# A change to a kernel

A Trainium2 kernel in raw Bass. Each change is traced through the code before it is run; then its result is given, and at the end why.

## The inputs

From the reference program:

~~~python
D_MODEL = 1024
BATCH = 1
SEQ = 256
DEPTH = 1
CTX_LEN = 256
GRID_W = 64
EPS = 1e-6
HG_HEADS = 4
HG_DK = 128
HG_DV = 128
HG_KDIM = HG_HEADS * HG_DK
HG_WIDTH = HG_HEADS * HG_DV
CHUNK = 32
HY_WIDTH = 512
HY_SHORT = 3
HY_EMB = 33
HY_FILTER_HIDDEN = 64
HY_FILTER_SCALE = 0.05
HY_DECAY_TARGET = 1e-2
HY_FAST_PCT = 0.3
HY_SLOW_PCT = 1.5
SPLIT_POINTS = (HG_KDIM, 2 * HG_KDIM, 3 * HG_KDIM, 3 * HG_KDIM + HG_WIDTH,
                3 * HG_KDIM + 2 * HG_WIDTH, 3 * HG_KDIM + 2 * HG_WIDTH + 3 * HY_WIDTH)
IN_WIDTH = 3 * HG_KDIM + 2 * HG_WIDTH + 3 * HY_WIDTH + 2 * D_MODEL
N_GROUPS = 4
EXPERTS_PER_GROUP = 8
TOP_K = 2
D_EXPERT = 512
F32 = jnp.float32
DEPTH_2 = 2
N_EVEN = (DEPTH_2 + 1) // 2
N_ODD = DEPTH_2 // 2
M_HEADS = 4
M_HEAD_DIM = D_MODEL // M_HEADS
M_WIDTH = M_HEADS * M_HEAD_DIM
M_CHUNK = 128
M_CONV = 3
P_WINDOWS = (2, 4, 8, 16)
P_GROUPS = len(P_WINDOWS)
P_GROUP_DIM = D_MODEL // P_GROUPS
P_WIDTH = P_GROUPS * P_GROUP_DIM
N_GATE = 4 * M_HEADS
def setup_inputs(seed=0):
    out = dict(first_inputs(seed))
    for name, value in second_inputs(seed + 1).items():
        if name != "x":
            out[name + "_2"] = value
    return out
def setup_inputs(seed=0):
    import zlib
    import numpy as np
    out = dict(_drawn_inputs(seed))
    spreads = {}
    factors = {'ctx': 7.865,
     'c_ctx': 8.0,
     'ada_b': 2.954,
     'norm1_g': 3.154,
     'hgrn_lb': 4.976,
     'hgrn_norm_g': 6.464,
     'hy_conv_b': 8.0,
     'hy_filt_b1': 3.851,
     'hy_filt_freq1': 5.291,
     'hy_filt_freq2': 6.272,
     'moe_router_g_b': 8.0,
     'moe_router_e_b': 4.723,
     'b_mod_2': 2.702,
     'g_pre_2': 3.625,
     'g_post_2': 6.809,
     'ab_mnorm_2': 8.0,
     'ab_pool_scale_2': 8.0,
     'c_sink_2': 64.0}
    for name, (base, spread) in spreads.items():
        noise = np.random.default_rng([zlib.crc32(name.encode()), seed]).standard_normal(out[name].shape)
        drawn = base * np.exp(spread * noise) if base else spread * noise
        out[name] = __import__('jax').numpy.asarray(drawn.astype(out[name].dtype))
    for name, factor in factors.items():
        out[name] = (out[name] * factor).astype(out[name].dtype)
    return out
~~~

## The kernel

This version passes the check below. Parts that the changes do not touch are left out, as marked.

~~~python
from contextlib import ExitStack
import numpy as np
import concourse.bass as bass
from concourse import mybir
F32 = mybir.dt.float32
I32 = mybir.dt.int32
ALU = mybir.AluOpType
ACT = mybir.ActivationFunctionType
AXX = mybir.AxisListType.X
P = 128
D = 1024
DT = D // P
# ... lines 13 to 21 left out
NX = NG * NE
N_WIDE = 8
# ... lines 24 to 172 left out
def build(nc, d, out):
    ctx = ExitStack()
    with ctx:
# ... lines 176 to 192 left out
        ring = sb("ring", [P, RING, SLOT])
# ... lines 194 to 1461 left out
        def mlstm_dve(dve, chain, m, h):
# ... lines 1463 to 1470 left out
            V.sem_inc(d_out, 1)
# ... lines 1472 to 1475 left out
            V.sem_inc(d_out, 1)
            a_seen()
            yield
            for step in range(2):
                for dr in range(2):
# ... lines 1481 to 1490 left out
                    V.sem_inc(d_out, 1)
# ... lines 1492 to 1502 left out
                    if m.has_update(step):
                        for j in range(2):
# ... lines 1505 to 1514 left out
                            V.sem_inc(d_out, 1)
# ... lines 1516 to 1539 left out
        def heads_dve(dve, m, hp):
            for hl in range(2):
# ... lines 1542 to 1546 left out
                nc.vector.sem_inc(d_out, 1)
# ... lines 1548 to 1616 left out
        def post_dve2(dve, chain, m):
# ... lines 1618 to 1632 left out
            V.sem_inc(d_out, 1)
            yield
        def next_dve(dve, chain, m, g, mod, at_scale):
# ... lines 1636 to 1644 left out
            nc.vector.sem_inc(d_out, 1)
# ... lines 1646 to 1719 left out
            modulate_act(act, mod1, 24, (0,))
            for n in range(4):
                act.wait_ge(hrow_mm, n + 1)
                nc.scalar.copy(hrows[:, n // 2, (n % 2) * 512:(n % 2 + 1) * 512], bank[2 + n % 2][:]).then_inc(hrow_out, 1)
            act.wait_ge(rt_x, 1)
            nc.scalar.activation(ex4, ex4, ACT.Exp).then_inc(rt_e, 1)
            head = head_act(act)
            next(head)
            act.wait_ge(rt_x, 2)
            nc.scalar.activation(r3, r3, ACT.Exp).then_inc(rt_e, 1)
            for _ in head:
                pass
        def router_dve(dve, chain):
            L = chain.link
            V = nc.vector
            coef_dve(chain, vec("n2g"), mod1, 32, (0,))
            modulate_dve(dve, (0,))
            ones_dve(mixers[0]).then_inc(pads_ready, 1)
            ck = vec("acv").rearrange("p (w n) -> p w n", w=3)[:, :, 8:16]
            nc.vector.tensor_scalar(ck, ck, MD ** -0.5, None, ALU.mult)
            dve.wait_ge(rt_mm, TT)
            for t in range(TT):
                L(V.tensor_tensor(lg[:, t, :], bank[0][:, 64 * t:64 * t + 36], router_b[:], ALU.add))
            s4, s8 = [P, TT, 4], [P, TT, 8]
            def first_max(x, shape, mx, eq, key, hot):
                L(V.tensor_reduce(mx[:, :, 0], x, AXX, ALU.max))
                L(V.tensor_tensor(eq, x, bc(mx, shape), ALU.is_equal))
                L(V.tensor_tensor(key, eq, bc(tie[:, 0:shape[2]].unsqueeze(1), shape), ALU.mult))
                L(V.tensor_reduce(r4[:, :, 0], key, AXX, ALU.max))
                L(V.tensor_tensor(hot, key, bc(r4, shape), ALU.is_equal))
            g4 = lg[:, :, 0:4]
            first_max(g4, s4, r1, eq4, key4, oh4)
            V.tensor_tensor(ex4, g4, bc(r1, s4), ALU.subtract).then_inc(rt_x, 1)
            dve.wait_ge(rt_e, 1)
            L(V.tensor_reduce(r2[:, :, 0], ex4, AXX, ALU.add))
            L(V.reciprocal(r2, r2))
            for g in range(NG):
                dst = el if g == 0 else tm8
                L(V.tensor_tensor(dst, lg[:, :, 4 + 8 * g:12 + 8 * g], bc(oh4[:, :, g:g + 1], s8), ALU.mult))
                if g:
                    L(V.tensor_tensor(el, el, tm8, ALU.add))
            first_max(el, s8, r1, eq8, key8, oh1)
            L(V.tensor_scalar(tm8, oh1, -BIG, None, ALU.mult))
            L(V.tensor_tensor(el, el, tm8, ALU.add))
            L(V.tensor_copy(r3, r1))
            first_max(el, s8, r1, eq8, key8, oh2)
            V.tensor_tensor(r3, r1, r3, ALU.subtract).then_inc(rt_x, 1)
            L(V.tensor_tensor(tm8, oh1, oh2, ALU.add))
            for g in range(NG):
                ins = V.tensor_tensor(member[:, :, g * NE:(g + 1) * NE], tm8, bc(oh4[:, :, g:g + 1], s8), ALU.mult)
            ins.then_inc(member_out, 1)
            dve.wait_ge(rt_e, 2)
            L(V.tensor_scalar(r1, r3, 1.0, None, ALU.add))
            L(V.reciprocal(r1, r1))
            L(V.tensor_tensor(r2, r2, r1, ALU.mult))
            L(V.tensor_tensor(r3, r2, r3, ALU.mult))
            L(V.tensor_tensor(oh1, oh1, bc(r2, s8), ALU.mult))
            L(V.tensor_tensor(oh2, oh2, bc(r3, s8), ALU.mult))
            L(V.tensor_tensor(oh1, oh1, oh2, ALU.add))
            for g in range(NG):
                L(V.tensor_tensor(comb[:, :, g * NE:(g + 1) * NE], oh1, bc(oh4[:, :, g:g + 1], s8), ALU.mult))
            dve.wait_ge(place_mm, 1)
            L(V.tensor_tensor(by_expert[:, :, 0:NX], bank[0][:, 0:2 * NX].rearrange("p (t e) -> p t e", e=NX), member, ALU.mult))
            L(V.tensor_copy(by_expert[:, :, NX:2 * NX], comb))
            L(V.scalar_tensor_tensor(out=key_row[:, 0:NX], in0=bank[1][:, 0:NX], scalar=float(NX), in1=slot_no[:, 0:NX], op0=ALU.mult, op1=ALU.subtract))
            V.tensor_copy(key_row[:, NX:2 * NX], key_row[:, 0:NX]).then_inc(lane_out, 1)
            dve.wait_ge(lane_mm, 1)
            both = slice(0, 2 * NX)
            L(V.tensor_copy(key_col[both, :], bank[2][both, 0:1]))
            L(V.tensor_scalar(above[both, :], key_row[both, 0:NX], key_col[both, :], None, ALU.is_gt))
            L(V.tensor_reduce(rank[both, :], above[both, :], AXX, ALU.add))
            L(V.tensor_copy(by_lane[both, :], bank[3][both, 0:T]))
            V.tensor_scalar(ranked[both, :], slot_no[both, 0:NX], rank[both, :], None, ALU.is_equal).then_inc(lane_out, 1)
            dve.wait_ge(lane_mm, 2)
            L(V.tensor_copy(ids, bank[0][:, 4 * NX:5 * NX]))
            L(V.tensor_scalar(last_col[:, 0:1], bank[0][:, 5 * NX:5 * NX + 1], float(NX * CAP_WIDE + 1), None, ALU.is_ge))
            L(V.tensor_scalar(last_col[:, 1:2], bank[0][:, 5 * NX + N_WIDE:5 * NX + N_WIDE + 1], float(NX * CAP_SLIM + 1), None, ALU.is_ge))
            V.tensor_tensor(over, last_col[:, 0:1], last_col[:, 1:2], ALU.max).then_inc(ids_out, 1)
            L(V.tensor_scalar(place.rearrange("p t e -> p (t e)"), bank[0][:, 0:2 * NX], -1.0, None, ALU.add))
            L(V.tensor_copy(comb_s.rearrange("p t e -> p (t e)"), bank[1][:, 0:2 * NX]))
# ... lines 1800 to 1806 stand in the diff
        gath = ar.take(DT, P)
        pick = ar.take(TT, P)
        pick_w = ar.take(TT, P)
        pick_t = ar.take(TT, P)
        psig = ar.take(512)
        phid = ar.take(512)
        phid_t = ar.take(4, P)
        py = ar.take(D)
        m_experts = ar.mark()
        extra = work[:, WORK - 2 * HALF:WORK].rearrange("p (s w) -> p s w", w=HALF)
        half_slot = [ring[:, s, i * HALF:(i + 1) * HALF] for s in moe_slots for i in range(2)] + [extra[:, i, :] for i in range(2)]
        step_in = [sem(f"step_in{i}") for i in range(4)]
        step_used = sem("step_used")
        load_at, filled_to = [], []
        for p, (_, experts) in enumerate(PASSES):
            for i in range(6):
                load_at.append(load_at[-1] + PASSES[(6 * p + i - 1) // 6][1] if load_at else 0)
                filled_to.append(16 * experts + (filled_to[-4] if len(filled_to) >= 4 else 0))
        gate_mm, up_mm, down_mm, silu_out, hid_out = sem("gate_mm"), sem("up_mm"), sem("down_mm"), sem("silu_out"), sem("hid_out")
        gath_mm, phid_mm, pick_mm, scat_mm = sem("gath_mm"), sem("phid_mm"), sem("pick_mm"), sem("scat_mm")
        acc_add = sem("acc_add")
        gath_out, phid_t_out, pick_t_out, py_out = sem("gath_out"), sem("phid_t_out"), sem("pick_t_out"), sem("py_out")
        pick_ready, pick_w_ready = sem("pick_ready"), sem("pick_w_ready")
        def expert_src(w, e):
            s = w[e:e + 1] if isinstance(e, int) else w[bass.ds(e, 1), :, :]
            return s.rearrange("e p n -> p (e n)")
        def half_src(w, e, half):
            return w[bass.ds(e, 1), :, half * HALF:(half + 1) * HALF].rearrange("e p n -> p (e n)")
        def sparse_sync(sp):
            f_next = f_early()
            for p, (first, experts) in enumerate(PASSES):
                e = [sp.value_load(ids[0:1, first + i:first + i + 1], min_val=0, max_val=NX - 1) for i in range(experts)]
                for j, w in enumerate((wg, wu, wd)):
                    for half in range(2):
                        n = 6 * p + 2 * j + half
                        for i in range(experts):
                            at = load_at[n] + i
                            if at >= NHALF:
                                sp.wait_ge(step_used, step_of[at - NHALF] + 1)
                            sp.dma_start(half_slot[at % NHALF], half_src(w, e[i], half)).then_inc(step_in[n % 4], 16)
                        while f_next < N_F and f_step[f_next - NF] < n:
                            f_load(sp, f_next)
                            f_next += 1
            for i in range(f_next, N_F):
                f_load(sp, i)
        step_of = [n for n in range(6 * NPASS) for _ in range(PASSES[n // 6][1])]
        FILL_FOUR, FILL_TWO = (2, 2, 2, 2, 2, 2, 2, 2, 2), (0, 0, 0, 1, 0, 1, 0, 0, 0)
        def fill(body, p, i):
            for _ in range((FILL_FOUR if PASSES[p][1] == 4 else FILL_TWO)[i]):
                next(body, None)
        def finish(body):
            for _ in body:
                pass
        def f_src(i):
            n = next((n for n in F_AT if F_AT[n] in (i, i - 1)), None)
            if i == F_POOL:
                return f_slot[i % NF].rearrange("p (k n) -> p k n", n=MD), d["ab_pool_w_2"].rearrange("g (k p) n -> p (g k) n", p=P)
            if i == F_POOL + 1:
                return f_slot[i % NF][:, 0:NPOOL * T].rearrange("p (g t) -> p g t", t=T), d["pool_inv"]
            half = i - F_AT[n]
            w = d["ab_w_in_2"][n] if n < 14 else d["ab_w_out_2"][n - 14]
            return f_slot[i % NF], w[:, half * HALF:(half + 1) * HALF]
        def f_load(sp, i):
            if i >= NF:
                sp.wait_ge(*f_free[i - NF])
            to, src = f_src(i)
            sp.dma_start(to, src).then_inc(f_in[i % NF], 16)
        def f_early():
            return NF + next(i for i in range(N_F) if f_step[i] > 0 or i >= F_AT[K[0]])
        def moe_sync(sp):
            sp.wait_ge(stage_done, 3 * 5)
            for i in range(f_early()):
                f_load(sp, i)
            sp.wait_ge(ids_out, 1)
            v = sp.value_load(over[0:1, 0:1], min_val=0, max_val=1)
            with sp.If(v == 0):
                sparse_sync(sp)
            with sp.Else():
                sp.wait_ge(stage_done, 3 * 6)
                dense_sync(sp)
# ... lines 1887 to 1931 left out
        def sparse_pe(pe, body):
# ... lines 1933 to 1940 left out
            def project(p, b, n, at):
                experts = PASSES[p][1]
# ... lines 1943 to 1954 left out
            def down(p, n):
                experts = PASSES[p][1]
# ... lines 1957 to 1978 left out
                    fill(body, p, 7 + t)
            gather(0)
            for p in range(NPASS):
                pe.wait_ge(gath_out, 2 * p + 2)
                if p:
                    pe.wait_ge(acc_add, 4 * p)
                project(p, 0, 6 * p, 0)
                project(p, 1, 6 * p + 2, 2)
                if p < NPASS - 1:
                    gather(p + 1)
                fill(body, p, 3)
                pe.wait_ge(hid_out, p + 1)
                for f in range(4):
                    mm = nc.tensor.transpose(bank[0][:, f * P:(f + 1) * P], phid[:, f * P:(f + 1) * P], ident[:])
                mm.then_inc(phid_mm, 1)
                pe.wait_ge(pick_w_ready, 2 * p + 2)
                for t in range(TT):
                    mm = nc.tensor.transpose(bank[1][:, t * P:(t + 1) * P], pick_w[:, t, :], ident[:])
                mm.then_inc(pick_mm, 1)
                fill(body, p, 4)
                if p < NPASS - 1:
                    pe.wait_ge(gath_out, 2 * p + 4)
                pe.wait_ge(phid_t_out, p + 1)
                down(p, 6 * p + 4)
                scatter(p)
            finish(body)
        def sparse_act(act, body):
            def take_gathered(p):
                act.wait_ge(gath_mm, 2 * p + 1)
                nc.scalar.copy(gath[:, 0:4, :].rearrange("p k s -> p (k s)"), bank[2][:]).then_inc(gath_out, 1)
            take_gathered(0)
            for p in range(NPASS):
                fill(body, p, 0)
                act.wait_ge(step_used, 6 * p + 2)
                if p:
                    act.wait_ge(hid_out, p)
                nc.scalar.activation(psig, bank[0][:], ACT.Silu).then_inc(silu_out, 1)
                fill(body, p, 1)
                fill(body, p, 2)
                if p < NPASS - 1:
                    act.wait_ge(step_used, 6 * p + 4)
                    take_gathered(p + 1)
                fill(body, p, 3)
                act.wait_ge(phid_mm, p + 1)
                nc.scalar.copy(phid_t.rearrange("p f s -> p (f s)"), bank[0][:]).then_inc(phid_t_out, 1)
                fill(body, p, 4)
                fill(body, p, 5)
                act.wait_ge(step_used, 6 * p + 6)
                if p:
                    act.wait_ge(scat_mm, 4 * p)
                nc.scalar.copy(py[:, 0:512], bank[2][:]).then_inc(py_out, 1)
                for i in (6, 7, 8):
                    fill(body, p, i)
            finish(body)
        def sparse_dve(dve, body):
            def take_gathered(p):
                dve.wait_ge(gath_mm, 2 * p + 2)
                nc.vector.tensor_copy(gath[:, 4:8, :].rearrange("p k s -> p (k s)"), bank[3][:]).then_inc(gath_out, 1)
            def slots(p, x):
                first, experts = PASSES[p]
                w = P // experts
                return x.rearrange("p t (e w) -> p t e w", e=experts), [P, TT, experts, w], first, experts, w
            def make_pick(p):
                o, shape, first, experts, w = slots(p, pick)
                nc.vector.tensor_tensor(o, bc(slot_no[:, 0:w].unsqueeze(1).unsqueeze(1), shape), bc(place[:, :, first:first + experts].unsqueeze(3), shape),
                                        ALU.is_equal).then_inc(pick_ready, 1)
            def make_pick_w(p):
                o, shape, first, experts, w = slots(p, pick_w)
                i = 2 * p + 1
                nc.vector.tensor_tensor(o, bc(slot_no[:, 0:w].unsqueeze(1).unsqueeze(1), shape), bc(place[:, :, first:first + experts].unsqueeze(3), shape),
                                        ALU.is_equal).then_inc(pick_w_ready, 1)
                dve.wait_ge(pick_w_ready, i)
                nc.vector.tensor_tensor(o, o, bc(comb_s[:, :, first:first + experts].unsqueeze(3), shape), ALU.mult).then_inc(pick_w_ready, 1)
            make_pick(0)
            make_pick_w(0)
            take_gathered(0)
            make_pick(1)
            for p in range(NPASS):
                for i in (0, 1, 2):
                    fill(body, p, i)
# ... lines 2059 to 2067 stand in the diff
                nc.vector.tensor_copy(pick_t.rearrange("p t s -> p (t s)"), bank[1][:, 0:TT * P]).then_inc(pick_t_out, 1)
                if p < NPASS - 1:
                    make_pick_w(p + 1)
                if p < NPASS - 2:
                    make_pick(p + 2)
                fill(body, p, 4)
# ... lines 2074 to 2080 stand in the diff
                fill(body, p, 6)
                for t in range(TT):
                    for half in range(2):
                        n = 2 * t + half
                        a = acc[:, t, half * 512:(half + 1) * 512]
                        dve.wait_ge(scat_mm, 4 * p + n + 1)
                        if p:
                            dve.wait_ge(acc_add, 4 * p - 3 + n)
                            nc.vector.tensor_tensor(a, a, bank[half][:], ALU.add).then_inc(acc_add, 1)
                        else:
                            nc.vector.tensor_copy(a, bank[half][:]).then_inc(acc_add, 1)
                    fill(body, p, 7 + t)
            finish(body)
        ar.to(m_moe)
        hid = ar.take(2, 4, T)
        sig = ar.take(2, 2, 512)
        ar.to(m_experts)
        mixers = [Mixer(0, False)]
        assert ar.at <= WORK - 5 * HALF, ar.at - WORK + 5 * HALF
        ar.to(m_cst)
        mixers.append(Mixer(1, True))
        def head_pe(pe):
            gates_pe(pe, mixers[0])
            yield
            yield from tiles_pe(pe, mixers[0], Q[0])
        def head_act(act):
            gate_in_act(act, mixers[0])
            for pair in range(2):
                raw_act(act, mixers[0], a_take(act), pair)
                yield
        def body_pe(pe):
            m = mixers[0]
            yield from tiles_pe(pe, m, K[0])
            yield from rows_pe(pe, m, V[0])
            yield from gate_cols_pe(pe, m)
            for hp in range(2):
                if hp:
                    yield from tiles_pe(pe, m, Q[1])
                    yield from tiles_pe(pe, m, K[1])
                    yield from rows_pe(pe, m, V[1])
                yield from mlstm_pe(pe, m, 2 * hp)
                yield from mlstm_pe(pe, m, 2 * hp + 1)
                yield from rows_pe(pe, m, O[hp])
                yield from rows_pe(pe, m, Z[hp])
                yield from heads_pe(pe, m, hp)
            for c in range(2):
                yield from tiles_pe(pe, m, PU[c])
            yield
            yield from pool_pe(pe, m)
            for c in range(2):
                yield from tiles_pe(pe, m, PG[c])
            yield from out_pe(pe, m)
            yield from norm_steps_pe(pe, m)
            yield from norm_steps_pe(pe, m)
        def body_act(act, chain):
            m = mixers[0]
            gate_exp_act(act, chain, m)
            yield from tiles_act(act, m, raw_act)
            yield from va_act(act, m, 0)
            yield from gate_cols_act(act, m)
            for hp in range(2):
                if hp:
                    yield from tiles_act(act, m, raw_act)
                    yield from tiles_act(act, m, raw_act)
                    yield from va_act(act, m, 1)
                yield from mlstm_act(act, m, 2 * hp)
                yield from mlstm_act(act, m, 2 * hp + 1)
                yield from o_act(act, m, hp)
                yield from z_act(act, m, hp)
                yield
            for c in range(2):
                yield from pu_act(act, m, c)
            for g in range(NPOOL + 1):
                yield
            for c in range(2):
                yield from pg_act(act, m, c)
            yield from out_act(act, m)
            yield from post_act(act, m)
            yield from next_act(act, m, x_new, 0, mod2, 24)
        def gates_in_dve(dve, chain, m):
# ... lines 2161 to 2280 left out
        def dense_dve(dve):
# ... lines 2282 to 2307 left out
            nc.vector.sem_inc(moe_ring_free, 2)
# ... lines 2309 to 2639 left out
        def _(sp):
# ... lines 2641 to 2645 left out
            last_use["experts"] = (moe_ring_free, 1)
            last_use["experts' last"] = (moe_ring_free, 2)
# ... lines 2648 to 2665 left out
~~~

## The check

Each version is built for the chip and then run in the instruction-level simulator with its race detector on. The run must end, and the outputs must be finite and agree with the reference within bounds. A version can fail by a data race, a semaphore race, a deadlock, NaN or inf, wrong values, a read of memory that it has not written, or a refusal by the build. The simulator fills memory that was never written with NaN and refuses most reads of bytes that still belong to an earlier tile.

## Change 1, to the kernel above

~~~diff
--- before.py
+++ after.py
@@ -1800,7 +1800,7 @@
         ar.to(m_moe)
         moe_ring_free = sem("moe_ring_free")
         wg, wu, wd = d["moe_w_gate"], d["moe_w_up"], d["moe_w_down"]
-        PASSES = [(N_WIDE + 4 * i, 4) for i in range((NX - N_WIDE) // 4)] + [(2 * i, 2) for i in range(N_WIDE // 2)]
+        PASSES = [(2 * i, 2) for i in range(N_WIDE // 2)] + [(N_WIDE + 4 * i, 4) for i in range((NX - N_WIDE) // 4)]
         NPASS = len(PASSES)
         HALF = SLOT // 2
         NHALF = 8
@@ -2059,9 +2059,7 @@
                 dve.wait_ge(step_used, 6 * p + 4)
                 dve.wait_ge(silu_out, p + 1)
                 nc.vector.tensor_tensor(phid, psig, bank[1][:], ALU.mult).then_inc(hid_out, 1)
-                if p == NPASS - 1:
-                    nc.vector.sem_inc(moe_ring_free, 1)
-                else:
+                if p < NPASS - 1:
                     take_gathered(p + 1)
                 fill(body, p, 3)
                 dve.wait_ge(pick_mm, p + 1)
@@ -2074,7 +2072,7 @@
                 fill(body, p, 5)
                 dve.wait_ge(step_used, 6 * p + 6)
                 if p == NPASS - 1:
-                    nc.vector.sem_inc(moe_ring_free, 1)
+                    nc.vector.sem_inc(moe_ring_free, 2)
                 if p:
                     dve.wait_ge(scat_mm, 4 * p)
                 nc.vector.tensor_copy(py[:, 512:1024], bank[3][:]).then_inc(py_out, 1)
~~~

### Trace

1. Hunks, in order.
 - `PASSES` now lists `(0,2),(2,2),(4,2),(6,2)` first, then the four-expert entries. It drives `load_at`, `filled_to`, `step_of`, `slots`, `fill`, the half slots, `step_in`, `step_used` and the columns of `pick` and `pick_w`.
 - In `sparse_dve`, the last pass no longer increments `moe_ring_free` after `hid_out`. `take_gathered(p + 1)` keeps its guard in inverted form.
 - The later `sem_inc(moe_ring_free, 1)`, after `step_used >= 6 * p + 6`, becomes an increment of 2.

2. Do the passes still cover every expert? `by_expert[:, :, NX:2 * NX]` and the four groups of eight give NX = 32. The new list covers 0 to 7 in four passes and 8 to 31 in six, so NPASS stays 10. Each rank keeps its width: `w = P // experts` is 64 for 0 to 7 and 32 for the others, as before. The capacity tests behind `over` therefore still describe the same experts. Only the summation order into `acc` changes.

3. Does the load numbering survive the 2-to-4 boundary?
 - First trips: `load_at` is 0, 2, 4, 6, 8, 10.
 - At n=23 it is 46. At n=24 the increment is `PASSES[23 // 6][1]` = 2, giving 48. At n=25 it is `PASSES[4][1]` = 4, giving 52.
 - At the last, n=59, it is 48 + 35*4 = 188, with loads 188 to 191.
 - `step_of` has 24*2 + 36*4 = 192 entries, so it matches.

4. Can a half slot be overwritten while PE reads it? Load 8 (n=4) waits for `step_used >= step_of[0] + 1` = 1. Loads 48 to 51 (n=24) wait for steps 20, 20, 21, 21 to be used. Loads 52 to 55 wait for 22, 22, 23, 23. Load 56 (n=26) waits for step 24. Load 191 waits for `step_of[183]` = 57. Every reuse names the previous tenant of `at % 8`.

5. Can two steps sharing `step_in[n % 4]` mix their DMA increments? The Trainium skill's DMA page warns that increments of in-flight DMAs on one semaphore can fill each other's count.
 - With two experts, step n+4 begins at load 2n+8 and waits for `step_of[2n]` = n to be used, so step n's data was already consumed.
 - Across the boundary n=24 waits for step 20, and n=25 waits for 22, which is past 21.
 - With four experts the distance is only two steps, which is stricter.
 - Counts: `filled_to[0]` = 32, `filled_to[20]` = 192, `filled_to[24]` = 256, and `filled_to[59]` = 6*32 + 9*64 = 768. These equal the increments issued.

6. Is the lost early release safe? The old final pass used two half slots per step. Its two down steps held four, leaving four free after `hid_out`. The new final pass puts four in step 58 and four in step 59, so loads 184 to 191 fill all eight. An increment after `hid_out` would have been premature, and the diff drops it. The remaining increment stands after `dve.wait_ge(step_used, 6 * p + 6)`, which is 60 at p=9. By then both down steps have been used. The waits `(moe_ring_free, 1)` and `(moe_ring_free, 2)` are both met there, and the total still equals the dense path's `sem_inc(moe_ring_free, 2)`.

7. Could the later release form a cycle? `sparse_sync` waits only on `step_used` and, through `f_load`, `f_free`. It issues all remaining `f_load`s before returning. The body's streamed weights in `f_slot` thus do not wait for `moe_ring_free` on the printed lines. `finish(body)` follows the increment.

8. Do the prefetches cross the width change? `make_pick(p + 2)` and `make_pick_w(p + 1)` take their own pass's `slots`. At p=2 `make_pick(4)` writes `[P, TT, 4, 32]`, and at p=3 `make_pick_w(4)` does the same. Both fill TT*128 columns, the range of the two-expert view. The waits `2 * p + 2`, `4 * p` and `6 * p + 4` count passes and tiles, not experts. `phid` is full width on both sides.

9. What of the body's schedule? `FILL_TWO` gives two steps per pass and `FILL_FOUR` eighteen. The old order advanced 108 steps and then 8; the new one 8 and then 108, still 116 in all. All engines select the table by the same `PASSES[p][1]`, so printed fills stay paired. After 8 steps the four-expert pairs start on an even step again.

10. Can SP block on `f_free` too early? `while ... f_step[f_next - NF] < n` is right only if `f_step` follows the new fill positions. A table fixed to the old order would place `f_load` too early and could stall the expert loads behind it. The definition of `f_step` is left out, so this cannot be decided. The printed neighbours (`load_at`, `filled_to`, `step_of`, `fill`) all derive from `PASSES`.

11. Weighing: no fault appears on printed lines. The riskiest access is the next user's write into the expert half slots. It is closed by the increment of 2 behind `dve.wait_ge(step_used, 6 * p + 6)`. The residual risk is a deadlock through the unseen `f_step`. The forecast is a pass.

Verdict before the run: it passes the check (chance of passing: 75 in 100).

### Result

The version passed the check. It also gave the right result on a Trainium2 chip.

## Why change 1 passed

A near version failed with a data race:

~~~text
RaceCondition: Single-core race (core 0)
WRITE(ring) without proper synchronization with prior op READ(ring) which is PE instruction #3319, but this WRITE is only synchronized with PE instructions through #3318. The current op is SDMA packets on HWDGE queue of SP (qSPDynamicHW) engines 0,1,2,3,4,5,6,7,8,9,10,11,12,13,14,15 (#273 on engine 0).
Prior Instruction I-9167 :  PE Matmult wait:S[step_in2]>=768 out=[dt.float32@bank2_set:[[512, 32], [1, 512]]] in=[dt.float32@ring_set+8192:[[12288, 128], [1, 512]], dt.float32@work_set+11326:[[33300, 128], [1, 32]]] start_tensor_calc=True stop_tensor_calc=False tile_size=(128, 32) tile_position=(0, 0) 
[cut]
~~~

From that version to this one:

~~~diff
--- before.py
+++ after.py
@@ -2060,7 +2060,5 @@
                 dve.wait_ge(silu_out, p + 1)
                 nc.vector.tensor_tensor(phid, psig, bank[1][:], ALU.mult).then_inc(hid_out, 1)
-                if p == NPASS - 1:
-                    nc.vector.sem_inc(moe_ring_free, 1)
-                else:
+                if p < NPASS - 1:
                     take_gathered(p + 1)
                 fill(body, p, 3)
@@ -2075,5 +2073,5 @@
                 dve.wait_ge(step_used, 6 * p + 6)
                 if p == NPASS - 1:
-                    nc.vector.sem_inc(moe_ring_free, 1)
+                    nc.vector.sem_inc(moe_ring_free, 2)
                 if p:
                     dve.wait_ge(scat_mm, 4 * p)
~~~

The easiest place to break was handing the expert half slots to the next user of `ring`. Under the new order the last pass (p = 9) has four experts, so steps 58 and 59 take loads 184 to 191 and fill all eight half slots. None is free before the down steps run.

The increment of `moe_ring_free` now stands only after `dve.wait_ge(step_used, 6 * p + 6)`, that is 60. Both `(moe_ring_free, 1)` and `(moe_ring_free, 2)` therefore wait until the two down steps have been used.

The near version kept `nc.vector.sem_inc(moe_ring_free, 1)` after `hid_out`, where only `step_used >= 58` (steps up to 57) is known. Its message names a Matmult waiting on `S[step_in2]>=768`. By the code's `filled_to`, the `step_in[2]` count of 768 belongs to step 58 (6 × 32 + 9 × 64), the first down half of the last pass. An SP DMA's write to `ring` was ordered only through PE #3318, and so not after #3319, which reads it. In the order before the change that early increment was sound: two experts per step left four half slots free at that point.

The rule, that a slot is released only after its last reader, comes from the code's waits and the message.

The trace in hindsight. The forecast was right. Step 6 decided it: it counted eight half slots held by steps 58 and 59, called an increment after `hid_out` premature, and closed the risk with the wait for 60. The near version's race is that case.

Recounted: `load_at` 48, 52 and 188, 192 entries in `step_of`, `step_of[183]` = 57, `filled_to` 192, 256 and 768, and 8 + 108 = 116 fill steps.

Step 10 rested on the left-out `f_step`; the pass shows that it caused no deadlock in that run. Steps 4 to 6 also rest on PE's increments of `step_used`, which are left out, and step 9 on partly unseen fills; the check found no race or deadlock there.

To carry over. When the order of passes over a shared ring changes, recount how many slots the new last pass holds at each early release. Check that the release waits for the last step that reads any of the slots it hands over.
